# A change to a kernel

A Trainium2 kernel in Tile for eight cores. Each change is traced through the code before it is run; then its result is given, and at the end why.

## The inputs

From the reference program:

~~~python
D_MODEL = 1024
BATCH = 1
SEQ = 128
DEPTH = 4
DEC_BATCH = 1
DEC_SEQ = 512
PAST_LEN = 128
GRID_W = 64
N_MIXERS = 3
N_HEADS = 16
N_KV_HEADS = 4
HEAD_DIM = D_MODEL // N_HEADS
Q_PER_KV = N_HEADS // N_KV_HEADS
QKV_DIM = (N_HEADS + 2 * N_KV_HEADS) * HEAD_DIM
WINDOW = 128
BLOCK = 128
ROPE_THETA = 10000.0
POOL_WINDOWS = (2, 4, 8, 16)
N_POOL_GROUPS = 4
POOL_GROUP_DIM = D_MODEL // N_POOL_GROUPS
N_FFT_GROUPS = 4
FFT_GROUP_DIM = D_MODEL // N_FFT_GROUPS
D_FF = ((8 * D_MODEL // 3 + 127) // 128) * 128
CONV_W = 3
EPS = 1e-6
NEG_INF = -1e30
N_ATTN_LAYERS = (DEPTH + 2) // 3
N_POOL_LAYERS = (DEPTH + 1) // 3
N_FFT_LAYERS = DEPTH // 3
kernel_name = 'hybrid_diffusion_prefix_trunk_step'
_drawn_inputs = setup_float32
def setup_float32(seed: int = 0) -> dict:
    key = jax.random.key(0)
    ks = jax.random.split(key, 24)
    def nrm(k, shape, scale=1.0):
        return jax.random.normal(k, shape, jnp.float32) * scale
    cache_shape = (DEC_BATCH, N_ATTN_LAYERS, PAST_LEN, N_KV_HEADS, HEAD_DIM)
    return {
        'x_prompt': nrm(ks[0], (BATCH, SEQ, D_MODEL)),
        'x_sample': nrm(ks[1], (DEC_BATCH, DEC_SEQ, D_MODEL)),
        'cache_k': nrm(ks[2], cache_shape),
        'cache_v': nrm(ks[3], cache_shape),
        'c': nrm(ks[4], (DEC_BATCH, D_MODEL)),
        'c_ctx': nrm(ks[5], (D_MODEL,)),
        'norm_mix': 1.0 + nrm(ks[6], (DEPTH, D_MODEL), 0.1),
        'norm_ffn': 1.0 + nrm(ks[7], (DEPTH, D_MODEL), 0.1),
        'ada_w': nrm(ks[8], (DEPTH, D_MODEL, 6 * D_MODEL), 0.5 * D_MODEL ** -0.5),
        'ada_b': nrm(ks[9], (DEPTH, 6 * D_MODEL), 0.02),
        'attn_w_qkv': nrm(ks[10], (N_ATTN_LAYERS, D_MODEL, QKV_DIM), D_MODEL ** -0.5),
        'attn_q_norm': 1.0 + nrm(ks[11], (N_ATTN_LAYERS, HEAD_DIM), 0.1),
        'attn_k_norm': 1.0 + nrm(ks[12], (N_ATTN_LAYERS, HEAD_DIM), 0.1),
        'attn_sink': nrm(ks[13], (N_ATTN_LAYERS, N_HEADS)),
        'attn_w_o': nrm(ks[14], (N_ATTN_LAYERS, N_HEADS * HEAD_DIM, D_MODEL), (N_HEADS * HEAD_DIM) ** -0.5),
        'pool_w': nrm(ks[15], (N_POOL_LAYERS, N_POOL_GROUPS, POOL_GROUP_DIM, POOL_GROUP_DIM), POOL_GROUP_DIM ** -0.5),
        'pool_scale': 1.0 + nrm(ks[16], (N_POOL_LAYERS, D_MODEL), 0.1),
        'fnet_w': nrm(ks[17], (N_FFT_LAYERS, D_MODEL, D_MODEL), D_MODEL ** -0.5),
        'ffn_w_in': nrm(ks[18], (DEPTH, D_MODEL, 2 * D_FF), D_MODEL ** -0.5),
        'ffn_conv_w': nrm(ks[19], (DEPTH, CONV_W, 2 * D_FF), CONV_W ** -0.5),
        'ffn_conv_b': nrm(ks[20], (DEPTH, 2 * D_FF), 0.02),
        'ffn_w_out': nrm(ks[21], (DEPTH, D_FF, D_MODEL), D_FF ** -0.5),
    }
def setup_float32(seed=0):
    import zlib
    import numpy as np
    out = dict(_drawn_inputs(seed))
    spreads = {}
    factors = {'cache_k': 3.174, 'attn_q_norm': 8.0, 'attn_sink': 8.0, 'ffn_conv_b': 5.079}
    for name, (base, spread) in spreads.items():
        noise = np.random.default_rng([zlib.crc32(name.encode()), seed]).standard_normal(out[name].shape)
        drawn = base * np.exp(spread * noise) if base else spread * noise
        out[name] = __import__('jax').numpy.asarray(drawn.astype(out[name].dtype))
    for name, factor in factors.items():
        out[name] = (out[name] * factor).astype(out[name].dtype)
    return out
def setup_inputs():
    return {k: jnp.asarray(v).astype(jnp.bfloat16) for k, v in setup_float32(0).items()}
~~~

## The kernel

This version passes the check below. Parts that the changes do not touch are left out, as marked.

~~~python
import math
import numpy as np
import ml_dtypes
from concourse import mybir, bass
M8 = ("core_a", "core_b", "hbm")
ALU = mybir.AluOpType
ACT = mybir.ActivationFunctionType
AX = mybir.AxisListType
BF = mybir.dt.bfloat16
F32 = mybir.dt.float32
I32 = mybir.dt.int32
EPS = 1e-6
P = 128
CH = [(256, 0), (256, 0), (128, 1)]
# ... lines 15 to 31 left out
def _tables():
# ... lines 33 to 45 left out
    rope = np.tile(np.stack([cos, sin], 0).reshape(2, 4, 128, 1, 64), (1, 1, 1, 3, 1))
# ... lines 47 to 80 left out
def kernel(tc, ins, outs):
    nc = tc.nc
    V, S, G, T, SP = nc.vector, nc.scalar, nc.gpsimd, nc.tensor, nc.sync
    groups = [list(range(8))]
    tabs = {k: nc.inline_tensor(v, name="tab_" + k) for k, v in _tables().items()}
# ... lines 86 to 89 left out
    with st:
        st.enter_context(tc.manual_schedule())
        cp = st.enter_context(tc.sbuf_pool(name="const", bufs=1))
        wp = st.enter_context(tc.sbuf_pool(name="wts", bufs=2))
        kp = st.enter_context(tc.sbuf_pool(name="work", bufs=2))
        sp = st.enter_context(tc.sbuf_pool(name="small", bufs=2))
        pp = st.enter_context(tc.psum_pool(name="psum", bufs=1))
        def ps(shape, dt, tag, bufs):
            return pp.tile(shape, dt, name="ps_" + tag, tag=tag, bufs=bufs)
        def after(inst, mark):
            if mark is not None:
                tc.add_manual_dep(inst.ins, mark.ins.name, mybir.DependencyInfo(mybir.DependencyClass.Sync, mybir.DependencyReason.DATA), reason="pace loads")
        def load(out, in_, mark=None):
# ... lines 103 to 109 stand in the diff
        S.dma_start(out=rows[16:40, :], in_=ins["ada_b"].rearrange("l (t p) -> (l t) p", p=P))
        S.dma_start(out=rows[40:44, :], in_=ins["norm_mix"][:, :])
        S.dma_start(out=rows[44:48, :], in_=ins["norm_ffn"][:, :])
        G.dma_start(out=rows[48:49, :], in_=ins["pool_scale"][:, :])
        adaw = {}
# ... lines 115 to 122 stand in the diff
        G.dma_start(out=xin[:, 0:4, :], in_=ins["x_sample"][0].rearrange("(t p) c -> p t c", p=P))
        G.dma_start(out=xin[:, 4, :], in_=ins["x_prompt"][0])
        wqkv = {}
        wo = {}
        def load_qkv(j, mark=None):
            t = wq1 if j == 1 else cp.tile([P, 8, 256], BF, name=f"wqkv{j}")
            src = ins["attn_w_qkv"][j].rearrange("(k p) c -> p k c", p=P)
            load(t[:, :, 0:128], src[:, :, bass.ds(pid * 128, 128)], mark)
            load(t[:, :, 128:192], src[:, :, bass.ds((pid // 2) * 64 + 1024, 64)], mark)
            load(t[:, :, 192:256], src[:, :, bass.ds((pid // 2) * 64 + 1280, 64)], mark)
            wqkv[j] = t
        def load_wo(j, mark=None):
            t = cp.tile([P, 8, P], BF, name=f"wo{j}")
            load(t[:], ins["attn_w_o"][j].rearrange("(k p) c -> p k c", p=P), mark)
# ... lines 137 to 140 left out
        rope = wq1[:].rearrange("p k c -> p (k c)")[:, 0:1536].rearrange("p (a f) -> p a f", a=2)
        identf = cp.tile([P, P], F32, name="identf")
        sink = cp.tile([P, 2, 16], BF, name="sink")
        gqk = cp.tile([P, 2, 2, 64], BF, name="gqk")
        ckin = cp.tile([P, 2, 2, 64], BF, name="ckin")
# ... lines 146 to 155 stand in the diff
                load(ckin[:, j, 0, :].unsqueeze(1), ins["cache_k"][0, j][:, bass.ds(pid // 2, 1), :], mark)
                load(cv[:, j, :].unsqueeze(1), ins["cache_v"][0, j][:, bass.ds(pid // 2, 1), :], mark)
            load(identf[:], tabs["identf"][:, :], mark)
        def load_conv(mark):
            for h in range(2):
                load(cw[12 * h:12 * h + 12, 0:352], ins["ffn_conv_w"].rearrange("l t c -> (l t) c")[:, bass.ds(pid * 352 + 2816 * h, 352)], mark)
                load(cw[24 + 4 * h:28 + 4 * h, 0:352], ins["ffn_conv_b"][:, bass.ds(pid * 352 + 2816 * h, 352)], mark)
# ... lines 163 to 166 left out
        def load_ffn(l, mark=None):
            a = winb[l % 2]
            src = ins["ffn_w_in"][l].rearrange("(k p) c -> p k c", p=P)
# ... lines 170 to 199 left out
        NT = [n // P for n, _ in CH]
        WID = [n + 2 * (n // P) for n, _ in CH]
        Hb = [[cp.tile([P, 8, WID[c] // 2], F32, name=f"H{g}_{c}") for c in range(3)] for g in range(2)]
        Ob = [cp.tile([P, 8, CH[c][0]], BF, name=f"O{c}") for c in range(3)]
        Zb = [cp.tile([P, 8, CH[c][0]], BF, name=f"Z{c}") for c in range(3)]
# ... lines 205 to 210 left out
        def bcast(dst, src, **kw):
            s = cc.sems[sem_i[0]]
            sem_i[0] += 1
            inc = cc.remote_dma_broadcast_einops(dst, src, remote_sem=s, **kw)
# ... lines 215 to 223 stand in the diff
        own = {}
        trig = {}
# ... lines 226 to 232 stand in the diff
                V.tensor_tensor(out=ms[:], in0=pa[:], in1=(ms[:] if h else adab[:, l, :].unsqueeze(2).broadcast_to([P, 6, 2])), op=ALU.add)
            trig[l] = bcast(Mb[:, l], ms[:].rearrange("p t c -> p (t c)"), repeat="R p f -> S p R f")
            yield
        def ada_own(l):
            mv = Mb[:, l].rearrange("p r (t c) -> p (r t) c", c=2).rearrange("p (m j) c -> p m j c", m=6)
            o = cp.tile([P, 6, 2], F32, name=f"own{l}")
            V.tensor_copy(o[:].unsqueeze(2), mv[:, :, bass.ds(pidv, 1), :])
            gs = cp.tile([P, 2, 2], F32, name=f"gs{l}")
            for w in range(2):
                V.scalar_tensor_tensor(out=gs[:, w, :], in0=o[:, 3 * w + 1, :], scalar=1.0, in1=cols[:, 40 + 4 * w + l:41 + 4 * w + l].broadcast_to([P, 2]), op0=ALU.add, op1=ALU.mult)
            sh = cp.tile([P, 2, 8, 2], BF, name=f"sh{l}")
            own[l] = (o, gs, sh)
        def ada_shift(l):
            mv = Mb[:, l].rearrange("p r (t c) -> p (r t) c", c=2).rearrange("p (m j) c -> p m j c", m=6)
            V.tensor_copy(own[l][2][:], mv[:, 0::3, :, :])
        for _ in ada(0):
# ... lines 249 to 259 stand in the diff
            S.activation(out=sq[:], in_=xc[c][:], func=ACT.Square)
            sq0.append(sq)
# ... lines 262 to 268 stand in the diff
        def prep_rope(j):
            g3 = gq8[:, j, :].rearrange("p (h d) -> p h d", h=3)
            V.tensor_copy(g3[:, 0:2, :], gqk[:, j, 0, :].unsqueeze(1).broadcast_to([P, 2, 64]))
            V.tensor_scalar(out=g3[:, 2, :], in0=gqk[:, j, 1, :], scalar1=8.0, scalar2=None, op0=ALU.mult)
            g4 = gq8[:, j, :].rearrange("p (g s e) -> p g s e", s=2, e=16)
            gw = sp.tile([P, 192], BF, name="gw", tag="gw")
            w4 = gw[:].rearrange("p (g s e) -> p g s e", s=2, e=16)
            for s_ in range(2):
                V.tensor_copy(w4[:, :, s_, :], g4[:, :, 1 - s_, :])
            V.tensor_tensor(out=cg[:, j], in0=rope[:, 0].rearrange("p (t f) -> p t f", t=4), in1=gq8[:, j, :].unsqueeze(1).broadcast_to([P, 4, 192]), op=ALU.mult)
            V.tensor_tensor(out=sg_[:, j], in0=rope[:, 1].rearrange("p (t f) -> p t f", t=4), in1=gw[:].unsqueeze(1).broadcast_to([P, 4, 192]), op=ALU.mult)
        sinks = cp.tile([P, 2, 2], F32, name="sinks")
        nsink = cp.tile([P, 2, 2], F32, name="nsink")
        ckT = cp.tile([P, 2, P], BF, name="ckT")
        def prep_attn():
            V.tensor_copy(sinks[:].unsqueeze(2), sink[:].rearrange("p j (k t) -> p j k t", t=2)[:, :, bass.ds(pidv, 1), :])
            V.tensor_scalar(out=nsink[:], in0=sinks[:], scalar1=-1.0, scalar2=None, op0=ALU.mult)
            for j in range(2):
                G.tensor_copy(ckin[:, j, 1, :], ckin[:, j, 0, :])
                pt = ps([P, P], BF, "tp", 1)
                T.transpose(pt[:], ckin[:, j].rearrange("p a d -> p (a d)"), ident[:])
                V.tensor_copy(ckT[:, j, :], pt[:])
        convc = cp.tile([P, 3, 32], F32, name="convc")
        convs = cp.tile([P, 3, 8], F32, name="convs")
        def prep_conv():
            for t in range(3):
                pt = ps([P, 32], BF, "tp", 1)
                T.transpose(pt[:], cw[:, t * P:(t + 1) * P], ident[0:32, 0:32])
                V.tensor_copy(convc[:, t, :], pt[:])
            V.tensor_reduce(out=convs[:], in_=convc[:, :, 0:24].rearrange("p t (g k) -> p t g k", k=3), axis=AX.X, op=ALU.add)
        ffc = {}
        def prep_ffn(l):
            sh = own[l][2]
            pw_ = ps([P, 6, 2], F32, "tp", 1)
            for mt in range(3):
                for h in range(2):
                    for k in range(8):
                        T.matmul(pw_[:, 2 * mt + h, :], lhsT=win[l][:, k, h, mt * P:(mt + 1) * P], rhs=sh[:, 1, k, :], start=(k == 0), stop=(k == 7))
            pad = kp.tile([P, 6, 2], BF, name="pad", tag="pad")
            V.tensor_scalar(out=pad[:], in0=pw_[:], scalar1=-1.0, scalar2=None, op0=ALU.mult)
            cb = kp.tile([P, 6, 2], F32, name="cb", tag="cb")
            cvv = convs[:].rearrange("p t (h l) -> p t h l", h=2)[:, :, :, l].unsqueeze(3).broadcast_to([P, 3, 2, 2])
            cbb = convc[:, :, 24:32].rearrange("p t (h l) -> p t h l", h=2)[:, :, :, l].unsqueeze(3).broadcast_to([P, 3, 2, 2])
            c4 = cb[:].rearrange("p (t h) c -> p t h c", h=2)
            V.tensor_tensor(out=c4, in0=pw_[:].rearrange("p (t h) c -> p t h c", h=2), in1=cvv, op=ALU.mult)
            V.tensor_tensor(out=c4, in0=c4, in1=cbb, op=ALU.add)
            dg = kp.tile([P, 6, 3, P], BF, name="dg", tag="dg", bufs=1)
            for mt in range(3):
                for h in range(2):
                    for i in range(3):
                        q = 12 * h + 3 * l + i
# ... lines 320 to 329 stand in the diff
                V.tensor_copy(b[:], pb[:])
                bias[j, cd] = b
                yield
        Wcs = cp.tile([P, 8, 256], BF, name="Wcs")
        def prep_fft():
            fv = fw[:].rearrange("p (g j) c -> p g j c", j=2)
# ... lines 336 to 342 stand in the diff
                    yield
        fsv = cp.tile([P, 2], F32, name="fsv")
        def prep_fsv(l):
            pv = ps([P, 2], F32, "tp", 1)
            for k in range(8):
                T.matmul(pv[:], lhsT=Wcs[:, k, 0:P], rhs=own[l][2][:, 0, k, :], start=(k == 0), stop=(k == 7))
            yield
            for cd, L in ((0, 512), (1, 128)):
                V.tensor_scalar(out=fsv[:, cd:cd + 1], in0=pv[:, cd:cd + 1], scalar1=math.sqrt(L / 256), scalar2=None, op0=ALU.mult)
        bg = []
        def fill(n):
            while n > 0 and bg:
                try:
                    next(bg[0])
                    n -= 1
                except StopIteration:
                    bg.pop(0)
        def drain():
            while bg:
                fill(1)
# ... lines 363 to 369 left out
        def send_a(l, w, c):
            n, cd = CH[c]
# ... lines 372 to 376 left out
        def send_b(c):
            n, cd = CH[c]
# ... lines 379 to 381 left out
            pq = ps([P, 2], F32, "tp", 1)
# ... lines 383 to 386 left out
            return bcast(Hb[g][c][:], hf[:], repeat="R p f -> S p R f")
        def recv(c):
            n = CH[c][0]
            Hf = cur[c]
            v = sp.tile([P, NT[c]], F32, name="ssv", tag=f"ssv{c}")
            V.tensor_reduce(out=v[:], in_=Hf[:, :, n // 2:].rearrange("p r t -> p t r"), axis=AX.X, op=ALU.add)
            r = sp.tile([P, NT[c]], F32, name="rr", tag=f"rr{c}")
            rsqrt(r[:], v[:], NT[c])
            return Hf[:].bitcast(BF), r
        def add_x(c, psum, gain):
            V.scalar_tensor_tensor(out=xc[c][:], in0=psum, scalar=gain, in1=xc[c][:], op0=ALU.mult, op1=ALU.add)
        qkT, vt, ys = {}, {}, {}
# ... lines 399 to 405 stand in the diff
            return pqs
        class Post:
            def __init__(self, j, c, pqs, r):
                self.j, self.c, self.pqs, self.r = j, c, pqs, r
                self.nt = NT[c]
            def rotate(self):
                j, c, nt = self.j, self.c, self.nt
                cd = CH[c][1]
                self.qf = qf = kp.tile([P, nt, 256], BF, name="qf", tag=f"qf{nt}", bufs=2)
                for i in range(nt):
                    V.scalar_tensor_tensor(out=qf[:, i, :], in0=self.pqs[i][:], scalar=self.r[:, i:i + 1], in1=bias[j, cd][:], op0=ALU.mult, op1=ALU.add)
                self.sq = kp.tile([P, nt, 192], F32, name="qsq", tag=("zs0" if c == 0 else "zs1" if c == 1 else "zs2"), bufs=1)
                S.activation(out=self.sq[:], in_=qf[:, :, 0:192], func=ACT.Square)
                self.t1 = t1 = kp.tile([P, nt, 192], BF, name="rt1", tag="rt1", bufs=2)
                if cd == 1:
                    V.tensor_tensor(out=t1[:, 0, :], in0=qf[:, 0, 0:192], in1=gq8[:, j, :], op=ALU.mult)
                else:
                    t2 = kp.tile([P, nt, 192], BF, name="rt2", tag="rt2", bufs=2)
                    V.tensor_tensor(out=t1[:], in0=qf[:, :, 0:192], in1=cg[:, j, 2 * c:2 * c + nt, :], op=ALU.mult)
                    for i in range(nt):
                        for s_ in range(2):
                            q4 = qf[:, i, 0:192].rearrange("p (g s e) -> p g s e", s=2, e=16)
                            o4 = t2[:, i].rearrange("p (g s e) -> p g s e", s=2, e=16)
                            sn = sg_[:, j, 2 * c + i, :].rearrange("p (g s e) -> p g s e", s=2, e=16)
                            V.tensor_tensor(out=o4[:, :, s_, :], in0=q4[:, :, 1 - s_, :], in1=sn[:, :, s_, :], op=ALU.mult)
# ... lines 431 to 440 left out
            def scale(self):
                c, nt, qk, ri, qf = self.c, self.nt, self.qk, self.ri, self.qf
                for i in range(nt):
                    V.tensor_scalar(out=qk[:, i, 128:256].rearrange("p (a d) -> p a d", a=2), in0=self.t1[:, i, 128:192].unsqueeze(1).broadcast_to([P, 2, 64]), scalar1=ri[:, i, 2:3], scalar2=None, op0=ALU.mult)
                yn = kp.tile([P, nt, 2], F32, name="yn", tag=f"yn{c}")
                V.tensor_scalar(out=yn[:], in0=ri[:, :, 0:2], scalar1=-1.0, scalar2=None, op0=ALU.mult)
                if c == 2:
                    self.kvs = kp.tile([P, 128], BF, name="kvs", tag="kvs")
                    G.tensor_copy(self.kvs[:, 0:64], qk[:, 0, 128:192])
                    G.tensor_copy(self.kvs[:, 64:128], qf[:, 0, 192:256])
                for i in range(nt):
                    vt[2 * c + i] = qf[:, i, 192:256]
# ... lines 453 to 459 stand in the diff
                (V.tensor_copy if i == 0 else S.copy)(t[:], pt[:])
                qkT[2 * c + i] = t
        def at_keys(j, t):
            if t == 4:
                return [(qkT[t][:, 128:256], vt[t], None)]
            keys = []
            for d in (-1, 0, 1):
                if 0 <= t + d < 4:
                    keys.append((qkT[t + d][:, 128:256], vt[t + d], None if d == 0 else (d + 1) // 2))
            keys.append((ckT[:, j, :], cv[:, j, :], None))
            return keys
        att = {}
        os_t = {}
        def at_mm(j, t):
            keys = at_keys(j, t)
            nk = len(keys)
# ... lines 476 to 482 stand in the diff
                        T.matmul(sc[:, a * P:(a + 1) * P], lhsT=ident[:], rhs=masks[:, mk, :], start=False, stop=True)
                scs.append(sc)
# ... lines 485 to 514 stand in the diff
                (V.tensor_copy if h == 0 else S.copy)(pT[:, 0:nk * P], pt[:, 0:nk * P])
                d["pT"].append(pT)
        def at_pv(t):
# ... lines 518 to 524 stand in the diff
            V.tensor_tensor(out=den[:], in0=den[:], in1=es[:], op=ALU.add)
            V.reciprocal(den[:], den[:])
            on = kp.tile([P, P], BF, name="on", tag="on")
            V.tensor_tensor(out=on[:].rearrange("p (h d) -> p h d", h=2), in0=po[:].rearrange("p (h d) -> p h d", h=2), in1=den[:].unsqueeze(2).broadcast_to([P, 2, 64]), op=ALU.mult)
            d["on"] = on
        def at_out(t):
            c, i = (t // 2, t % 2)
            if i == 0:
                os_t[c] = kp.tile([P, CH[c][0]], BF, name="os", tag=f"os{c}")
            pt = ps([P, P], BF, "tp", 1)
            T.transpose(pt[:], att[t]["on"][:], ident[:])
            V.tensor_copy(os_t[c][:, i * P:(i + 1) * P], pt[:])
# ... lines 537 to 552 stand in the diff
            a.scale()
            b.norms()
            qkv_tr(0, a.qk)
            at_mm(j, 0)
# ... lines 557 to 595 stand in the diff
            p = Post(j, 2, qkv_mm(j, 2, H), r)
            yield
            p.rotate()
            p.norms()
            yield
            p.scale()
            qkv_tr(2, p.qk)
            yield
            at_mm(j, 4)
            at_max(j, 4)
            at_exp(4)
            yield
            at_pt(4)
            yield
            at_pv(4)
            bcast(KV[j][:], p.kvs[:], repeat="R p f -> S p R f")
            yield
            at_out(4)
            yield
        def out_p(l, j):
            pm_ = wo_mm(j, 2)
            add_x(2, pm_[:], own[l][0][:, 2, 1:2])
            send_a(l, 1, 2)
            for i_out, off in ((2, 0), (3, 64)):
                SP.dma_start(out=outs[i_out][0, j], in_=KV[j][:].rearrange("p (g b) f -> p g b f", b=2)[:, :, 0, off:off + 64])
            yield
# ... lines 622 to 628 stand in the diff
            if eng == 0:
                S.activation(out=y[:, 0:w], in_=py[:], func=ACT.Copy, scale=r[:, i:i + 1])
            else:
                V.tensor_scalar(out=y[:, 0:w], in0=py[:], scalar1=r[:, i:i + 1], scalar2=None, op0=ALU.mult)
# ... lines 633 to 639 stand in the diff
                tin = (0, 1, 2) if c == 0 else (1, 2, 3)
                for a, t in enumerate(tin):
# ... lines 642 to 648 stand in the diff
            else:
                for t in range(4):
                    for s_ in range(2):
                        off = (t * 2 + s_) * 512 + 256 * c
                        T.matmul(po[:], lhsT=ys[t][:, s_ * P:(s_ + 1) * P], rhs=dftL[:, off:off + 256], start=(t == 0 and s_ == 0), stop=(t == 3 and s_ == 1))
            return po
        def fft_shift(l, c):
            cd = CH[c][1]
            if c != 1:
                V.scalar_tensor_tensor(out=xc[c][:, 0:1], in0=fsv[:, cd:cd + 1], scalar=own[l][0][:, 2, cd:cd + 1], in1=xc[c][:, 0:1], op0=ALU.mult, op1=ALU.add)
        MIX = {1: (pool_mm, Wp, 128), 2: (fft_mm, Wcs, 256)}
        def mix_s(l):
            mm, W, w = MIX[l]
# ... lines 662 to 667 left out
            ys = {t: tok_mm(hr[t // 2][0], t % 2, W, w, hr[t // 2][1], t, t % 2) for t in range(4)}
            fill(1)
            for c in range(2):
                po = mm(c, ys)
# ... lines 672 to 676 left out
        def mix_p(l):
            mm, W, w = MIX[l]
# ... lines 679 to 681 left out
            H, r = recv(2)
            ys = {4: tok_mm(H, 0, W, w, r, 4, 0)}
            yield
            po = mm(2, ys)
# ... lines 686 to 692 left out
        acts = [cp.tile([P, 3, CH[c][0]], BF, name=f"act{c}") for c in range(3)]
        def edges(l, cd):
            V.tensor_copy(us[cd][:, :, 0::us[cd].shape[2] - 1], ffc[l][0][:, :, cd:cd + 1].broadcast_to([P, 6, 2]))
        def scale_diag(c):
            H, r = recv(c)
            rh = sp.tile([P, NT[c]], BF, name="rh", tag=f"rh{c}")
            V.tensor_copy(rh[:], r[:])
            rl = sp.tile([P, NT[c]], F32, name="rl", tag=f"rl{c}")
            V.tensor_tensor(out=rl[:], in0=r[:], in1=rh[:], op=ALU.subtract)
            D = kp.tile([P, 2, NT[c], P], BF, name="rD", tag=f"zs{c}", bufs=1)
            for e, sc in enumerate((r, rl)):
# ... lines 704 to 709 stand in the diff
                self.n, self.cd = CH[c]
                self.base = 1 + (256 if c == 1 else 0)
                self.rb = kp.tile([P, self.n], F32, name="rb", tag=f"rb{c}", bufs=1)
                self.late = []
            def diag(self):
                self.D = scale_diag(self.c)[1]
            def evac(self, m, pu):
# ... lines 717 to 729 stand in the diff
                    self.late.append((m, pu))
                    for a in self.late:
                        self.evac(*a)
                else:
                    self.evac(m, pu)
                return i
        def conv(l, c, mt):
# ... lines 737 to 743 stand in the diff
                    T.matmul(pc[:, h, :], lhsT=dg[:, m, i, :], rhs=us[cd][:, m, base - 1 + i:base - 1 + i + n], start=(i == 0), stop=(i == 2))
            sg = kp.tile([P, 256], BF, name="sg", tag="sg", bufs=2)
            S.activation(out=sg[:, 0:n], in_=pc[:, 0, :], func=ACT.Silu, bias=cb[:, 2 * mt, cd:cd + 1])
            V.scalar_tensor_tensor(out=acts[c][:, mt, :], in0=pc[:, 1, :], scalar=cb[:, 2 * mt + 1, cd:cd + 1], in1=sg[:, 0:n], op0=ALU.add, op1=ALU.mult)
        zs_t = {}
        def down(l, c, mo):
# ... lines 750 to 756 stand in the diff
            (S.copy if mo % 2 else V.tensor_copy)(zs_t[c][:, mo, :], pd[:])
            if mo == 7:
# ... lines 759 to 770 stand in the diff
                i = u0.step(m)
                if m == 0 and hook:
                    hook(i)
# ... lines 774 to 784 stand in the diff
                elif m == 5:
                    conv(l, 0, 1)
            drain()
# ... lines 788 to 792 left out
            for mo in range(4):
                down(l, 0, mo)
# ... lines 795 to 801 left out
            if l == 3:
# ... lines 803 to 808 left out
                drain()
# ... lines 810 to 818 left out
            drain()
        def ffn_p(l):
            edges(l, 1)
            u = Up(l, 2)
            u.diag()
            for m in range(6):
                u.step(m)
                yield
            for mt in range(3):
                conv(l, 2, mt)
                yield
            for mo in range(0, 8, 2):
                down(l, 2, mo)
                down(l, 2, mo + 1)
                yield
        def z_p(l):
            zsum(l, 2)
            send_a(l + 1, 0, 2)
            yield
            send_b(2)
            yield
        def store(c):
# ... lines 841 to 847 stand in the diff
                F = Ob[c][:].rearrange("p a b -> p (a b)")[:, i * 1024:(i + 1) * 1024]
                bcast(F.rearrange("p (r f) -> p r f", r=8), ft[:], repeat="R p f -> S p R f")
                dst = outs[1][0, t * P:(t + 1) * P, :] if cd == 0 else outs[0][0]
                SP.dma_start(out=dst, in_=F)
        ada_own(0)
        for c, (n, cd) in enumerate(CH):
            hf = kp.tile([P, WID[c] // 2], F32, name=f"hs{c}", tag=f"hs{c}")
            V.tensor_scalar(out=hf[:].bitcast(BF)[:, 0:n], in0=xc[c][:], scalar1=own[0][1][:, 0, cd:cd + 1], scalar2=None, op0=ALU.mult)
            V.tensor_scalar(out=hf[:, n // 2:], in0=pq0[:, 2 * c:2 * c + NT[c]], scalar1=EPS / 8, scalar2=None, op0=ALU.add)
# ... lines 857 to 884 stand in the diff
            load_ada(2, sent[0])
            yield
# ... lines 887 to 893 stand in the diff
            load_ffn(2, m)
        def late1():
            load_ada(3, sent[0])
            yield
        ffn_s(1, [z_p(0), ada(2), mix_p(1), late1()], [ffn_p(1), prep_fft(), prep_fsv(2)], hk1, lambda: (ada_own(2), ada_shift(2)))
        mix_s(2)
        prep_ffn(2)
        def hk2(m):
            load_ffn(3, m)
        def late2():
            load_qkv(1, sent[0])
# ... lines 905 to 911 stand in the diff
        def last():
            yield from ffn_p(3)
            zsum(3, 2)
# ... lines 915 to 918 stand in the diff
~~~

## The check

Each version is built for the chip and then run in the instruction-level simulator with its race detector on. The run must end, and the outputs must be finite and agree with the reference within bounds. A version can fail by a data race, a semaphore race, a deadlock, NaN or inf, wrong values, a read of memory that it has not written, or a refusal by the build. The simulator fills memory that was never written with NaN and refuses most reads of bytes that still belong to an earlier tile. Tile gives a tile its slot at its first write; tiles of one tag take their slots in the order in which the code first writes them, while other ready work may be reordered; a deadlock over slots is found when the kernel is built.

## Change 1, to the kernel above

~~~diff
--- before.py
+++ after.py
@@ -103,7 +103,6 @@
             after(SP.dma_start(out=out, in_=in_), mark)
         ident = cp.tile([P, P], BF, name="ident")
         rows = cp.tile([64, P], BF, name="rows")
-        V.memset(rows[:], 0.0)
         S.dma_start(out=rows[0:8, :], in_=ins["c"].rearrange("b (k p) -> (b k) p", p=P))
         S.dma_start(out=rows[8:16, :], in_=ins["c_ctx"].rearrange("(k p) -> k p", p=P))
         S.dma_start(out=ident[:], in_=tabs["ident"][:, :])
@@ -115,8 +114,9 @@
         def load_ada(l, mark=None):
             t = wp.tile([P, 8, 768], BF, name="adaw", tag="adaw", bufs=1)
             src = ins["ada_w"][l].rearrange("(k p) c -> p k c", p=P)
-            for h in range(2):
-                load(t[:, 4 * h:4 * h + 4], src[:, 4 * h:4 * h + 4], mark)
+            w = 4 if l else 2
+            for h in range(0, 8, w):
+                load(t[:, h:h + w], src[:, h:h + w], mark)
             adaw[l] = t
         load_ada(0)
         xin = cp.tile([P, 5, P], BF, name="xin")
@@ -146,10 +146,10 @@
         cv = cp.tile([P, 2, 64], BF, name="cv")
         cw = cp.tile([32, 384], BF, name="cw")
         V.memset(cw[:], 0.0)
-        S.dma_start(out=gqk[:, :, 0, :], in_=ins["attn_q_norm"].rearrange("j d -> (j d)").partition_broadcast(P).rearrange("p (j d) -> p j d", j=2))
-        S.dma_start(out=gqk[:, :, 1, :], in_=ins["attn_k_norm"].rearrange("j d -> (j d)").partition_broadcast(P).rearrange("p (j d) -> p j d", j=2))
-        load(rope, tabs["rope"][:, :, :])
         def load_small(mark):
+            load(gqk[:, :, 0, :], ins["attn_q_norm"].rearrange("j d -> (j d)").partition_broadcast(P).rearrange("p (j d) -> p j d", j=2), mark)
+            load(gqk[:, :, 1, :], ins["attn_k_norm"].rearrange("j d -> (j d)").partition_broadcast(P).rearrange("p (j d) -> p j d", j=2), mark)
+            load(rope, tabs["rope"][:, :, :], mark)
             load(masks[:], tabs["masks"][:, :, :], mark)
             load(sink[:], ins["attn_sink"].rearrange("j h -> (j h)").partition_broadcast(P).rearrange("p (j h) -> p j h", j=2), mark)
             for j in range(2):
@@ -215,9 +215,9 @@
             cc.wait_inc(s, inc, acquire=[dst])
             return cc.last_trigger
         pt = ps([P, 64], BF, "tp", 1)
-        T.transpose(pt[:], rows[:], ident[0:64, 0:64])
+        T.transpose(pt[:, 0:49], rows[0:49, :], ident[0:49, 0:49])
         cols = cp.tile([P, 64], F32, name="cols")
-        V.tensor_copy(cols[:], pt[:])
+        V.tensor_copy(cols[:, 0:49], pt[:, 0:49])
         csil = cp.tile([P, 8, 2], BF, name="csil")
         S.activation(out=csil[:].rearrange("p k c -> p c k"), in_=cols[:, 0:16].rearrange("p (c k) -> p c k", c=2), func=ACT.Silu)
         adab = cols[:, 16:40].rearrange("p (l t) -> p l t", l=4)
@@ -226,7 +226,7 @@
         def ada(l):
             ms = sp.tile([P, 6, 2], F32, name="ms", tag="ms")
             for h in range(2):
-                pa = ps([P, 6, 2], F32, "mm", 4)
+                pa = ps([P, 6, 2], F32, "mm", 3)
                 for t in range(6):
                     for k in range(4):
                         T.matmul(pa[:, t, :], lhsT=adaw[l][:, 4 * h + k, t * P:(t + 1) * P], rhs=csil[:, 4 * h + k, :], start=(k == 0), stop=(k == 3))
@@ -249,11 +249,11 @@
             pass
         xc = [cp.tile([P, n], F32, name=f"x{c}") for c, (n, _) in enumerate(CH)]
         sq0 = []
-        pq0 = ps([P, 8], F32, "sc", 3)
+        pq0 = ps([P, 8], F32, "sc", 4)
         for c in range(3):
             for i in range(NT[c]):
                 t = 2 * c + i
-                pt = ps([P, P], BF, "mm", 4)
+                pt = ps([P, P], BF, "mm", 3)
                 T.transpose(pt[:], xin[:, t, :], ident[:])
                 (V.tensor_copy if i == 0 else S.copy)(xc[c][:, i * P:(i + 1) * P], pt[:])
             sq = kp.tile([P, CH[c][0]], BF, name=f"sq{c}", tag=f"sq{c}")
@@ -262,7 +262,6 @@
         for c in range(3):
             for i in range(NT[c]):
                 T.matmul(pq0[:, 2 * c + i:2 * c + i + 1], lhsT=sq0[c][:, i * P:(i + 1) * P], rhs=ones[:], start=True, stop=True)
-        load_small(trig[0])
         gq8 = cp.tile([P, 2, 192], BF, name="gq8")
         cg = cp.tile([P, 2, 4, 192], BF, name="cg")
         sg_ = cp.tile([P, 2, 4, 192], BF, name="sg_")
@@ -320,10 +319,10 @@
                         V.tensor_scalar(out=dg[:, 2 * mt + h, i, :], in0=ident[:], scalar1=convc[:, mt, q:q + 1], scalar2=None, op0=ALU.mult)
             ffc[l] = (pad, cb, dg)
         bias = {}
-        def prep_bias(l, j):
+        def prep_bias(l, j, conds=(0, 1)):
             sh = own[l][2]
-            for cd in range(2):
-                pb = ps([P, 256], F32, "sc", 3)
+            for cd in conds:
+                pb = ps([P, 256], F32, "sc", 4)
                 for k in range(8):
                     T.matmul(pb[:], lhsT=sh[:, 0, k, cd:cd + 1].broadcast_to([P, P]), rhs=wqkv[j][:, k, :], start=(k == 0), stop=(k == 7))
                 b = kp.tile([P, 256], F32, name="qb", tag=f"rb{cd}", bufs=1)
@@ -336,7 +335,7 @@
             wv = Wcs[:].rearrange("p (g t) c -> p g t c", t=2)
             for ct in range(2):
                 for s_ in range(2):
-                    pf = ps([P, 4, P], F32, "sc", 3)
+                    pf = ps([P, 4, P], F32, "sc", 4)
                     for jt in range(2):
                         T.matmul(pf[:], lhsT=dftD[:, jt, s_, ct * P:(ct + 1) * P], rhs=fv[:, :, jt, :], start=(jt == 0), stop=(jt == 1))
                     V.tensor_copy(wv[:, :, ct, s_ * P:(s_ + 1) * P], pf[:])
@@ -399,7 +398,7 @@
         def qkv_mm(j, c, H):
             pqs = []
             for i in range(NT[c]):
-                pq = ps([P, 256], F32, "mm", 4)
+                pq = ps([P, 256], F32, "mm", 3)
                 for k in range(8):
                     T.matmul(pq[:], lhsT=H[:, k, i * P:(i + 1) * P], rhs=wqkv[j][:, k, :], start=(k == 0), stop=(k == 7))
                 pqs.append(pq)
@@ -453,7 +452,7 @@
                     ys[2 * c + i] = (ri[:, i, 0:2], yn[:, i, :])
         def qkv_tr(c, qk):
             for i in range(NT[c]):
-                pt = ps([P, 256], BF, "mm", 4)
+                pt = ps([P, 256], BF, "mm", 3)
                 T.transpose(pt[:, 0:128], qk[:, i, 0:128], ident[:])
                 T.transpose(pt[:, 128:256], qk[:, i, 128:256], ident[:])
                 t = kp.tile([P, 256], BF, name="qkT", tag=f"qkT{2 * c + i}", bufs=1)
@@ -476,7 +475,7 @@
             scs = []
             for h in range(2):
                 hs = slice(64 * h, 64 * h + 64)
-                sc = ps([P, nk * P], F32, "sc", 3)
+                sc = ps([P, nk * P], F32, "sc", 4)
                 for a, (kt, _, mk) in enumerate(keys):
                     T.matmul(sc[:, a * P:(a + 1) * P], lhsT=qkT[t][hs, 0:128], rhs=kt[hs, :], start=True, stop=(mk is None))
                     if mk is not None:
@@ -485,30 +484,27 @@
             att[t] = dict(keys=keys, scs=scs)
         def at_max(j, t):
             d = att[t]
+            nk = len(d["keys"])
             mx = sp.tile([P, 2], F32, name="mx", tag="mx")
-            for h in range(2):
-                V.tensor_reduce(out=mx[:, h:h + 1], in_=d["scs"][h][:], axis=AX.X, op=ALU.max)
-            d["nm"] = nm = sp.tile([P, 2], F32, name="nm", tag="nm", bufs=3)
-            V.tensor_tensor(out=nm[:], in0=mx[:], in1=ys[t][1], op=ALU.mult)
-            V.tensor_tensor(out=nm[:], in0=nm[:], in1=nsink[:, j, :], op=ALU.min)
+            nm = sp.tile([P, 2], F32, name="nm", tag="nm", bufs=3)
             d["es"] = es = sp.tile([P, 2], F32, name="es", tag="es", bufs=3)
-            V.tensor_tensor(out=es[:], in0=sinks[:, j, :], in1=nm[:], op=ALU.add)
-        def at_exp(t):
-            d = att[t]
-            nk = len(d["keys"])
             d["den"] = den = sp.tile([P, 2], F32, name="den", tag="den", bufs=3)
             d["prs"] = []
             for h in range(2):
+                V.tensor_reduce(out=mx[:, h:h + 1], in_=d["scs"][h][:], axis=AX.X, op=ALU.max)
+                V.scalar_tensor_tensor(out=nm[:, h:h + 1], in0=mx[:, h:h + 1], scalar=ys[t][1][:, h:h + 1], in1=nsink[:, j, h:h + 1], op0=ALU.mult, op1=ALU.min)
                 pr = kp.tile([P, 512], BF, name="pr", tag="pr", bufs=4)
-                S.activation(out=pr[:, 0:nk * P], in_=d["scs"][h][:], func=ACT.Exp, bias=d["nm"][:, h:h + 1], scale=ys[t][0][:, h:h + 1], accum_out=den[:, h:h + 1])
+                S.activation(out=pr[:, 0:nk * P], in_=d["scs"][h][:], func=ACT.Exp, bias=nm[:, h:h + 1], scale=ys[t][0][:, h:h + 1], accum_out=den[:, h:h + 1])
                 d["prs"].append(pr)
-            S.activation(out=d["es"][:], in_=d["es"][:], func=ACT.Exp)
+            V.tensor_tensor(out=es[:], in0=sinks[:, j, :], in1=nm[:], op=ALU.add)
+        def at_exp(t):
+            S.activation(out=att[t]["es"][:], in_=att[t]["es"][:], func=ACT.Exp)
         def at_pt(t):
             d = att[t]
             nk = len(d["keys"])
             d["pT"] = []
             for h in range(2):
-                pt = ps([P, 512], BF, "mm", 4)
+                pt = ps([P, 512], BF, "mm", 3)
                 for a in range(nk):
                     T.transpose(pt[:, a * P:(a + 1) * P], d["prs"][h][:, a * P:(a + 1) * P], ident[:])
                 pT = kp.tile([P, 512], BF, name="pT", tag="pT", bufs=3)
@@ -518,7 +514,7 @@
             d = att[t]
             nk = len(d["keys"])
             den, es = d["den"], d["es"]
-            po = ps([P, P], F32, "mm", 4)
+            po = ps([P, P], F32, "mm", 3)
             for h in range(2):
                 for a, (_, vv, _m) in enumerate(d["keys"]):
                     T.matmul(po[:, 64 * h:64 * h + 64], lhsT=d["pT"][h][:, a * P:(a + 1) * P], rhs=vv, start=(a == 0), stop=(a == nk - 1))
@@ -537,16 +533,18 @@
             if i == NT[c] - 1:
                 bcast(Ob[c][:], os_t[c][:], repeat="R p f -> S p R f")
         def wo_mm(j, c):
-            pm_ = ps([P, CH[c][0]], F32, "mm", 4)
+            pm_ = ps([P, CH[c][0]], F32, "mm", 3)
             for k in range(8):
                 T.matmul(pm_[:], lhsT=wo[j][:, k, :], rhs=Ob[c][:, k, :], start=(k == 0), stop=(k == 7))
             return pm_
-        def attn_s(l, j):
+        def attn_s(l, j, hook=None):
             g = own[l][0][:, 2, 0:1]
             H0, r0 = recv(0)
             H1, r1 = recv(1)
             a = Post(j, 0, qkv_mm(j, 0, H0), r0)
             b = Post(j, 1, qkv_mm(j, 1, H1), r1)
+            if hook:
+                hook()
             a.rotate()
             a.norms()
             b.rotate()
@@ -557,39 +555,38 @@
             b.scale()
             at_max(j, 0)
             at_exp(0)
+            if j == 1:
+                fill(2)
             qkv_tr(1, b.qk)
             at_mm(j, 1)
             at_max(j, 1)
+            at_exp(1)
             at_pt(0)
-            at_exp(1)
             at_mm(j, 2)
             at_pv(0)
             at_max(j, 2)
+            at_exp(2)
             at_pt(1)
-            at_exp(2)
             at_out(0)
             at_mm(j, 3)
             at_pv(1)
             at_max(j, 3)
+            at_exp(3)
             at_pt(2)
-            at_exp(3)
             at_out(1)
             at_pv(2)
             at_pt(3)
             at_out(2)
-            fill(1)
             at_pv(3)
+            at_out(3)
             pa = wo_mm(j, 0)
-            at_out(3)
             add_x(0, pa[:], g)
             send_a(l, 1, 0)
-            fill(2)
+            fill(1)
             send_b(0)
-            fill(3)
             pb = wo_mm(j, 1)
             add_x(1, pb[:], g)
             send_a(l, 1, 1)
-            fill(2)
             send_b(1)
         def attn_p(j):
             H, r = recv(2)
@@ -622,7 +619,7 @@
             send_b(2)
             yield
         def tok_mm(H, i, W, w, r, t, eng):
-            py = ps([P, w], F32, "mm", 4)
+            py = ps([P, w], F32, "mm", 3)
             for k in range(8):
                 T.matmul(py[:], lhsT=H[:, k, i * P:(i + 1) * P], rhs=W[:, k, :], start=(k == 0), stop=(k == 7))
             y = kp.tile([P, 256], BF, name="y", tag=f"y{t}", bufs=1)
@@ -633,7 +630,7 @@
             return y
         gp = cp.tile([P, 2], F32, name="gp")
         def pool_mm(c, ys):
-            po = ps([P, CH[c][0]], F32, "mm", 4)
+            po = ps([P, CH[c][0]], F32, "mm", 3)
             if c == 2:
                 T.matmul(po[:], lhsT=ys[4][:, 0:P], rhs=pm[:, 2048:2176], start=True, stop=True)
             else:
@@ -642,7 +639,7 @@
                     T.matmul(po[:], lhsT=ys[t][:, 0:P], rhs=pm[:, 512 * t + 256 * c:512 * t + 256 * c + 256], start=(a == 0), stop=(a == 2))
             return po
         def fft_mm(c, ys):
-            po = ps([P, CH[c][0]], F32, "mm", 4)
+            po = ps([P, CH[c][0]], F32, "mm", 3)
             if c == 2:
                 for s_ in range(2):
                     T.matmul(po[:], lhsT=ys[4][:, s_ * P:(s_ + 1) * P], rhs=dftL[:, 4096 + 128 * s_:4224 + 128 * s_], start=(s_ == 0), stop=(s_ == 1))
@@ -704,6 +701,7 @@
                 for i in range(NT[c]):
                     V.tensor_scalar(out=D[:, e, i, :], in0=ident[:], scalar1=sc[:, i:i + 1], scalar2=None, op0=ALU.mult)
             return H, D
+        MS = (("mm", 3), ("sc", 4))
         class Up:
             def __init__(self, l, c):
                 self.l, self.c = l, c
@@ -717,13 +715,13 @@
                 V.tensor_tensor(out=us[self.cd][:, m, self.base:self.base + self.n], in0=pu[:], in1=self.rb[:], op=ALU.mult)
             def step(self, m):
                 H = cur[self.c][:].bitcast(BF)
-                pu = ps([P, self.n], F32, "mm", 4)
+                pu = ps([P, self.n], F32, *MS[m % 2])
                 for k in range(8):
                     i = T.matmul(pu[:], lhsT=win[self.l][:, k, m % 2, (m // 2) * P:(m // 2 + 1) * P], rhs=H[:, k, 0:self.n], start=(k == 0), stop=(k == 7))
                 if m < 1:
                     self.late.append((m, pu))
                 elif m == 1:
-                    pr = ps([P, self.n], F32, "sc", 3)
+                    pr = ps([P, self.n], F32, "mm", 3)
                     for e in range(2):
                         T.matmul(pr[:], lhsT=onesb[:], rhs=self.D[:, e].rearrange("p t q -> p (t q)"), start=(e == 0), stop=(e == 1))
                     S.copy(self.rb[:], pr[:])
@@ -737,7 +735,7 @@
             n, cd = CH[c]
             base = 1 + (256 if c == 1 else 0)
             pad, cb, dg = ffc[l]
-            pc = ps([P, 2, n], F32, "sc", 3)
+            pc = ps([P, 2, n], F32, "sc", 4)
             for h in range(2):
                 m = 2 * mt + h
                 for i in range(3):
@@ -750,7 +748,7 @@
             n, cd = CH[c]
             if mo == 0:
                 zs_t[c] = kp.tile([P, 8, n], BF, name="zs", tag=f"zs{c}", bufs=1)
-            pd = ps([P, n], F32, "mm", 4)
+            pd = ps([P, n], F32, *MS[mo % 2])
             for kk in range(3):
                 kpn = P if kk < 2 else 96
                 T.matmul(pd[:], lhsT=wout[l][0:kpn, kk, mo * P:(mo + 1) * P], rhs=acts[c][0:kpn, kk, :], start=(kk == 0), stop=(kk == 2))
@@ -759,12 +757,11 @@
                 bcast(Zb[c][:], zs_t[c][:], rearrange="R p S f -> S p R f")
         def zsum(l, c):
             n, cd = CH[c]
-            pz = ps([P, n], F32, "mm", 4)
+            pz = ps([P, n], F32, "mm", 3)
             for k in range(8):
                 T.matmul(pz[:], lhsT=ident[:], rhs=Zb[c][:, k, :], start=(k == 0), stop=(k == 7))
             add_x(c, pz[:], own[l][0][:, 5, cd:cd + 1])
         def ffn_s(l, up_bg, tail_bg, hook=None, mid=None):
-            edges(l, 0)
             u0, u1 = Up(l, 0), Up(l, 1)
             u0.diag()
             for m in range(6):
@@ -774,11 +771,13 @@
                 if m == 2:
                     u1.diag()
                     bg.extend(up_bg)
-                if m > 2:
+                if m > 1:
                     fill(1)
             for m in range(6):
                 u1.step(m)
-                if m in (1, 3, 5):
+                if m == 2:
+                    edges(l, 0)
+                if m < 5:
                     fill(1)
                 if m == 3:
                     conv(l, 0, 0)
@@ -841,7 +840,7 @@
             cd = CH[c][1]
             for i in range(NT[c]):
                 t = 2 * c + i
-                pt = ps([P, P], F32, "mm", 4)
+                pt = ps([P, P], F32, "mm", 3)
                 T.transpose(pt[:], xc[c][:, i * P:(i + 1) * P], identf[:])
                 ft = kp.tile([P, P], BF, name="ft", tag="ft")
                 (V.tensor_copy if i == 0 else S.copy)(ft[:], pt[:])
@@ -857,28 +856,34 @@
             gen[c] ^= 1
             cur[c] = Hb[0][c]
             mk = bcast(Hb[0][c][:], hf[:], repeat="R p f -> S p R f")
+            if c == 0:
+                first = mk
         ada_shift(0)
-        for _ in prep_bias(0, 0):
+        for _ in prep_bias(0, 0, (0,)):
             pass
-        prep_rope(0)
+        load_small(first)
         load_wo(0, mk)
         load_conv(mk)
         load_ffn(0, mk)
         load_ada(1, mk)
         load_pool(mk)
         load_fft(mk)
-        prep_attn()
+        def mid_qkv():
+            prep_rope(0)
+            for _ in prep_bias(0, 0, (1,)):
+                pass
+            prep_attn()
+        ap = attn_p(0)
+        bg.append(ap)
+        attn_s(0, 0, mid_qkv)
+        bg.clear()
+        prep_conv()
+        prep_ffn(0)
         def prep0():
-            prep_conv()
-            yield
             prep_pool()
+            yield
             prep_rope(1)
             yield
-            prep_ffn(0)
-            yield
-        bg.extend([attn_p(0), prep0()])
-        attn_s(0, 0)
-        drain()
         def hk0(m):
             load_ffn(1, m)
         def ld0():
@@ -887,7 +892,7 @@
         def out_p0():
             yield from out_p(0, 0)
             sent[0] = None
-        ffn_s(0, [out_p(0, 0), ada(1)], [ffn_p(0)], hk0, lambda: ((ada_own(1), ada_shift(1)), load_ada(2, mk)))
+        ffn_s(0, [ap, ada(1), prep0(), out_p(0, 0)], [ffn_p(0)], hk0, lambda: ((ada_own(1), ada_shift(1)), load_ada(2, mk)))
         mix_s(1)
         prep_ffn(1)
         def hk1(m):
@@ -905,7 +910,7 @@
             load_wo(1, sent[0])
             yield
         ffn_s(2, [z_p(1), ada(3), mix_p(2), late2()], [ffn_p(2), prep_bias(3, 1)], hk2, lambda: (ada_own(3), ada_shift(3)))
-        bg.extend([z_p(2), attn_p(1)])
+        bg.append(z_p(2))
         attn_s(3, 1)
         drain()
         prep_ffn(3)
@@ -915,4 +920,4 @@
             yield
             store(2)
             yield
-        ffn_s(3, [out_p(3, 1)], [last()])
+        ffn_s(3, [attn_p(1), out_p(3, 1)], [last()])
~~~

### Trace

1. Hunks in order.
- `V.memset(rows[:], 0.0)` goes. The transpose of `rows` shrinks to 49 partitions and the copy to `cols[:, 0:49]`.
- `load_ada(0)` becomes four DMAs of two k-slices.
- The `gqk` and `rope` loads move into `load_small`, which is now called with `first`.
- PSUM tag `mm` goes 4 to 3 and `sc` goes 3 to 4. `pr` in `Up.step` moves to `mm`; odd `Up.step` and `down` tiles move to `sc` through `MS`.
- `prep_bias` takes `conds`. `mid_qkv` runs `prep_rope(0)`, bias 1 and `prep_attn` between the QKV matmuls and `a.rotate()`.
- `at_max` takes over the Exp with accumulate; `at_exp` keeps only the sink.
- The fills change, and `at_out(3)` precedes `wo_mm(j, 0)`. `edges(l, 0)` moves to `u1` m == 2.
- `attn_p` is deferred into `ffn_s(0)` and `ffn_s(3)`. `prep_conv` and `prep_ffn(0)` run before `ffn_s(0)`.

2. Are any unwritten `rows` bytes read? Writes cover 0:8, 8:16, 16:40, 40:44, 44:48 and 48:49, so rows 0 to 48 are complete. The transpose reads `rows[0:49, :]` against `ident[0:49, 0:49]` and writes `pt[:, 0:49]`. Printed readers of `cols` are 0:16, 16:40 and `40 + 4 * w + l` up to 47. `pool_scale` is row 48; its reader is left out. Columns 49 to 63 have no printed reader, so nothing unwritten is consumed here.

3. `load_ada`: with l = 0, w = 2, h = 0, 2, 4, 6, slices 0:2 to 6:8. With l > 0, w = 4, h = 0, 4. All eight k-slices are written either way.

4. Is `gqk` or `rope` read before its load? The trace order is `first = mk` at c == 0, `ada_shift(0)`, `prep_bias(0, 0, (0,))`, `load_small(first)`, then `attn_s`, where `mid_qkv` calls `prep_rope(0)`. Bias 0 reads `sh` and `wqkv[0]`, neither of which is in `load_small`. The readers of `gqk`, `rope`, `ckin` and `sink` all follow their writes in the code, so tracked dependencies hold them. `prep_rope(1)` reads `rope` inside `ffn_s(0)`, before `late2` overwrites that storage with `load_qkv(1)`.

5. PSUM space: 3 + 4 + 1 (`tp`) is 8 banks, as was 4 + 3 + 1. The largest tiles, `[P, 4, P]` and `[P, 2, 256]` F32 among them, have 2048 bytes, one bank each.

6. Can three `mm` slots hold the QKV phase? `a` takes two `pq` tiles and `b` takes two, before `a.rotate()` is written. The fourth first-write therefore waits for the release of a's first `pq`, whose reader is `a.rotate()`. Between them sits `mid_qkv`: bias 1 matmuls into `sc` and a VectorE copy. If each engine kept strict trace order, TensorE would stand at the fourth `pq`, the bias matmul would queue behind it, and VectorE's bias copy would stand before `a.rotate()`: a cycle.

7. Does that cycle close? Only the first writes within one tag keep code order; other ready work may be reordered. The bias matmul is in tag `sc`, and the `prep_attn` transposes are in `tp`. Neither comes after the fourth `pq` in its tag order, and neither reads it. `a.rotate()` reads a's tiles, `r0` and `bias[0, 0]`, which is already traced. So rotate can run, release a slot and admit the fourth matmul. For j == 1 there is no hook, and rotate follows directly. What `manual_schedule()` does to that freedom is not shown; it is the one exposed point, and no printed line makes the cycle certain.

8. `mm` in `ffn_s(0)`: `fill(1)` in `attn_s` runs `ap` through `recv(2)` and one `pq`, which stays held. `u0.step(0)` takes one `mm` (late), step 1 takes `sc` and `pr` takes `mm`: three in all. Both evacuations follow in step 1, so step 2 has a slot. At m == 2 the fill runs `p.rotate()`, which frees the `pq`.

9. Does bias tile `rb1` die too early? `bias[0, 1]` and `u1.rb` share tag `rb1` with one buffer. The last reader of the bias is `ap`'s rotate, in the fill at `u0` m == 2; `u1.rb` is first written in `u1.step(1)`. In layer 3, `attn_p(1)` does QKV at m == 2 and rotate at m == 3, again before `u1.step(1)`. The same holds for `zs2`: `sq` comes before `ffn_p`'s diagonal.

10. `bg` by hand in `ffn_s(0)`: u0 fills at m = 2, 3, 4, 5 and u1 at 0 to 4. `ap` has six yields left, so it ends at the third u1 fill and `ada(1)` starts. `drain()` finishes `prep0` and `out_p(0, 0)`, which follows `ap`'s `at_out(4)`. `ffn_p(0)` is in the tail, after `out_p` sends H. In layer 3 `fill(2)` runs both halves of `z_p(2)` before `attn_p(1)` receives.

11. `at_max` arithmetic: `nm = min(mx * yn, nsink)` in one `scalar_tensor_tensor` with a `[P, 1]` F32 scalar, the same value as before. All its inputs are in SBUF, and `sc` is read by the reduce and by the Exp, which are tracked reads. `es` is sinks + nm, formed before `at_exp`. `pr` has four buffers: t = 0 and t = 1 fill them, and `at_pt(0)` is traced before `at_max(j, 2)`. `den` and `es` have three; `at_pv(0)` precedes `at_max(j, 2)`. `d["nm"]` has no printed reader left.

12. The DVE-to-ACT handoff of `nm` and the same-engine chain need waits. The Trainium skill on VectorE warns that the drain does not make a same-engine read after write safe; the semaphores here come from tracked tile accesses.

13. `edges(l, 0)` at `u1` m == 2 precedes `conv(l, 0, 0)` at m == 3. That conv also reads chunk 1's first column for rows 0 and 1, evacuated in `u1.step(1)`. `edges` touches only the end columns, while `evac` starts at base 1.

14. Remote reuse: can a peer overwrite `Hb[0][2]` while the late `attn_p(0)` still reads it? The peer's `z_p(0)` needs this core's `Zb[2]`, sent after `ffn_p(0)`, which reads H from `out_p`, after `ap`. In layer 3 the `store(2)` broadcast into `Ob[2]` needs every core's Z, sent after its `wo_mm(1, 2)`. Both chains close.

15. Weighing: the unwritten-byte, one-buffer and remote-overwrite questions close on printed lines. The riskiest new access is the fourth `pq` on three `mm` slots across `mid_qkv`; it closes because `a.rotate()` needs nothing behind that slot. A strictly ordered build would give a deadlock, the leading alternative. The forecast is a pass.

Verdict before the run: it passes the check (chance of passing: 66 in 100).

### Result

The version deadlocked.

~~~text
concourse.bass_interp.DeadlockException: Deadlock detected!
Tile ps_mm_385 (needed by I-386, InstMatmult from kernel.py::403) is waiting for a slot of tag 'mm' of pool 'psum' (bufs=3); all of that tag's slots are held by ps_mm_358, ps_mm_367, ps_mm_376.
If the tiles on a line above must be live at the same time, raise bufs= for their tag or give some of them another tag.
Core 0, ins I-387, InstMatmult from kernel.py::403 deadlocked waiting for instruction I-386, InstMatmult from kernel.py::403 to start in instruction I-387
Core 0, ins I-388, InstMatmult from kernel.py::403 deadlocked waiting for instruction I-387, InstMatmult from kernel.py::403 to start in instruction I-388
Core 0, ins I-402, InstMatmult from kernel.py::327 deadlocked waiting for instruction I-393, InstMatmult from kernel.py::403 to start in instruction I-402
Core 0, ins I-403, InstMatmult from kernel.py::327 deadlocked waiting for instruction I-402, InstMatmult from kernel.py::327 to start in instruction I-403
Core 0, ins I-404, InstMatmult from kernel.py::327 deadlocked waiting for instruction I-403, InstMatmult from kernels/tile_own_c
~~~

## Trying a fix

Steps 6 and 7 found the cycle, and step 7 wrongly dismissed it. `ps_mm_385` is b's second `pq`; `ps_mm_358`, `ps_mm_367` and `ps_mm_376` fill `bufs=3`. I-402, the bias matmul at line 327, waits behind I-393: under `manual_schedule()` TensorE keeps code order. The fourth tile needs another tag.

~~~diff
--- before.py
+++ after.py
@@ -399,5 +399,5 @@
             pqs = []
             for i in range(NT[c]):
-                pq = ps([P, 256], F32, "mm", 3)
+                pq = ps([P, 256], F32, *MS[i])
                 for k in range(8):
                     T.matmul(pq[:], lhsT=H[:, k, i * P:(i + 1) * P], rhs=wqkv[j][:, k, :], start=(k == 0), stop=(k == 7))
~~~

The four `pq` tiles take two slots of `mm` and two of `sc`; the bias tile is a third in `sc`, so nothing before `a.rotate()` needs a release. Both rotates precede `at_mm(j, 0)`, and the bank total stays 8. `MS` is bound before any call. In `ffn_s(0)` the held prompt `pq`, the late `pu` and `pr` make exactly three in `mm`. What remains is a fault hidden later, in left-out lines or in the 49-column transpose. Chance of passing: 80 in 100.

The patched version passed the check.

The run confirms that the split lets the build order every instruction and that the outputs pass; the patched version was not run on a chip. It cures the fault and keeps all of the change, at the price of two `sc` slots during QKV. "Steps 6 and 7 found the cycle" is loose: step 6 did. "The fourth tile needs another tag" is too strong: rotating chunk 0 before chunk 1's matmuls would also free a slot, if `prep_rope(0)`, whose `cg` and `sg_` that rotate reads, were written before it. "Nothing before `a.rotate()` needs a release" holds only for releases that `a.rotate()` makes: `tp` has one slot, and the second transpose of `prep_attn` waits for the copy of the first, which is written before it.

## Why change 1 failed

The deciding rule is that work traced on one engine keeps its written order under `tc.manual_schedule()`, whatever tags its tiles have. The message shows this for TensorE. The VectorE leg is inferred: chunk 0's two tiles, `r0` and `bias[0, 0]` come before the blocked tile, so what can hold `a.rotate()` is its place behind the hook's VectorE work that waits for TensorE, first of all `V.tensor_copy(b[:], pb[:])`. In the passing kernel four `mm` slots held all four tiles, and no hook stood there.

On a chip. The build stops while the instructions are being ordered, so no program exists and nothing reaches a chip.

The trace in hindsight. Step 7 said: "So rotate can run, release a slot and admit the fourth matmul." It assumed that the bias matmul in tag `sc` could pass the blocked `mm` matmul, and that rotate could pass the bias copy. A difference of tag says nothing about an engine's queue. Its list of what `a.rotate()` reads was also short: `cg` and `sg_` come from `prep_rope(0)`, inside the hook, though the two operations that read chunk 0's `pq` tiles do not need them.

The printed `st.enter_context(tc.manual_schedule())` should have made strict written order the working assumption. Step 7 relied on reordering, and only then named that call and set it aside as unknown. Step 15 repeated the error when it said that the slot question closes.

Step 5's bank total was right but could not see this, since it counts space and not tiles live at once. The remark on j == 1 holds: with no hook, no bias work stands between the tiles and rotate. The slot count in step 8 and the order in step 10 stand, and the patched version keeps both: the prompt's single `pq` has i = 0 and stays in `mm`.

To carry over. When a change lowers a tag's slot count or inserts work between a tile's write and its read, count the tiles live there, and under `manual_schedule` follow each engine's written order, not only the order within the tag.
